# A change to a kernel

A Trainium2 kernel in Tile. Each change is traced through the code before it is run; then its result is given, and at the end why.

## The inputs

From the reference program:

~~~python
D_MODEL = 2048
BATCH = 1
SEQ = 256
DEPTH = 1
SWA_Q_HEADS = 16
SWA_KV_HEADS = 2
SWA_HEAD_DIM = 64
SWA_WINDOW = 128
GDN_HEADS = 4
GDN_HEAD_DIM = 128
GDN_CONV = 4
GDN_CHUNK = 64
N_MEM = 256
XA_HEADS = 4
XA_HEAD_DIM = 128
D_FF = 4 * D_MODEL
N_BRANCH = 3
RMS_EPS = 1e-6
L2_EPS = 1e-6
SWA_Q_W = SWA_Q_HEADS * SWA_HEAD_DIM
SWA_KV_W = SWA_KV_HEADS * SWA_HEAD_DIM
GDN_W = GDN_HEADS * GDN_HEAD_DIM
XA_W = XA_HEADS * XA_HEAD_DIM
IN_SPLITS = (SWA_Q_W, SWA_KV_W, SWA_KV_W, 3 * GDN_W, GDN_HEADS, GDN_HEADS, GDN_W, XA_W, N_BRANCH * D_MODEL)
IN_WIDTH = sum(IN_SPLITS)
kernel_name = 'hybrid_swa_sink_gdn_memxattn_relu2_block'
_drawn_inputs = setup_inputs
def setup_inputs(seed: int = 0) -> dict:
    key = jax.random.key(seed)
    ks = jax.random.split(key, 20)
    f32 = jnp.float32
    L, D = DEPTH, D_MODEL
    def nrm(k, shape, scale):
        return jax.random.normal(k, shape, f32) * scale
    x = nrm(ks[0], (BATCH, SEQ, D), 1.0)
    mem = nrm(ks[1], (BATCH, N_MEM, D), 1.0)
    g_mix = 1.0 + nrm(ks[2], (L, D), 0.02)
    w_in = nrm(ks[3], (L, D, IN_WIDTH), D ** -0.5)
    sinks = nrm(ks[4], (L, SWA_Q_HEADS), 0.5)
    conv_w = nrm(ks[5], (L, GDN_CONV, 3 * GDN_W), GDN_CONV ** -0.5)
    a_log = jnp.log(jax.random.uniform(ks[6], (L, GDN_HEADS), f32, 1.0, 16.0))
    dt = jnp.exp(jax.random.uniform(ks[7], (L, GDN_HEADS), f32, math.log(1e-3), math.log(1e-1)))
    dt_bias = dt + jnp.log(-jnp.expm1(-dt))
    gdn_norm_w = 1.0 + nrm(ks[8], (L, GDN_HEAD_DIM), 0.02)
    g_mem = 1.0 + nrm(ks[9], (L, D), 0.02)
    w_mem_kv = nrm(ks[10], (L, D, 2 * XA_W), D ** -0.5)
    w_swa_up = nrm(ks[11], (L, SWA_Q_W, D), SWA_Q_W ** -0.5)
    w_gdn_up = nrm(ks[12], (L, GDN_W, D), GDN_W ** -0.5)
    w_xa_up = nrm(ks[13], (L, XA_W, D), XA_W ** -0.5)
    w_out = nrm(ks[14], (L, D, D), D ** -0.5)
    g_mlp = 1.0 + nrm(ks[15], (L, D), 0.02)
    w_mlp_in = nrm(ks[16], (L, D, D_FF), D ** -0.5)
    w_mlp_out = nrm(ks[17], (L, D_FF, D), D_FF ** -0.5)
    g_final = 1.0 + nrm(ks[18], (D,), 0.02)
    return {'x': x, 'mem': mem, 'g_mix': g_mix, 'w_in': w_in, 'sinks': sinks, 'conv_w': conv_w,
            'a_log': a_log, 'dt_bias': dt_bias, 'gdn_norm_w': gdn_norm_w, 'g_mem': g_mem,
            'w_mem_kv': w_mem_kv, 'w_swa_up': w_swa_up, 'w_gdn_up': w_gdn_up, 'w_xa_up': w_xa_up,
            'w_out': w_out, 'g_mlp': g_mlp, 'w_mlp_in': w_mlp_in, 'w_mlp_out': w_mlp_out,
            'g_final': g_final}
def setup_inputs(seed=0):
    import zlib
    import numpy as np
    out = dict(_drawn_inputs(seed))
    spreads = {}
    factors = {'g_mix': 4.746,
     'sinks': 200.0,
     'gdn_norm_w': 23.003,
     'g_mem': 36.314,
     'g_mlp': 13.191,
     'g_final': 22.861}
    for name, (base, spread) in spreads.items():
        noise = np.random.default_rng([zlib.crc32(name.encode()), seed]).standard_normal(out[name].shape)
        drawn = base * np.exp(spread * noise) if base else spread * noise
        out[name] = __import__('jax').numpy.asarray(drawn.astype(out[name].dtype))
    for name, factor in factors.items():
        out[name] = (out[name] * factor).astype(out[name].dtype)
    return out
~~~

## The kernel

This version passes the check below.

~~~python
from collections import defaultdict, deque
from contextlib import ExitStack
import numpy as np
import concourse.bass as bass
import concourse.tile as tile
from concourse import mybir
from concourse._compat import with_exitstack
F32 = mybir.dt.float32
F32R = mybir.dt.float32r
AF = mybir.ActivationFunctionType
ALU = mybir.AluOpType
AX = mybir.AxisListType
P = 128
T = 256
NT = 2
D = 2048
KD = D // P
CH = 64
EPS = 1e-6
CW = 1024
KC = CW // 512
WKV = KC * 264
WMAX = max(CW, WKV)
RATE_A, RATE_B, RATE_C = 0.7, 0.45, 0.5
NEG = -1.0e30
RAW, SPL = 4, 4
AHEAD = 2
V_GMIX, V_GMEM, V_GMLP, V_GFIN, V_CONV, V_NORM, V_SINK, V_ALOG, V_DTB, V_END = (
    0, 16, 32, 48, 64, 112, 113, 129, 133, 137)
C_ID, C_PREV, C_CUR, C_CUM, C_BLK, C_DEC, C_LVL = range(7)
LEVELS = (1, 2, 4, 8, 16, 32)
C_END = C_LVL + len(LEVELS)
@with_exitstack
def tile_layer(ctx: ExitStack, tc: tile.TileContext, xT, memT, wmk, wmv, wq, wkv, wqc, wqkv, wz, wg, wua, wub, wuc, wo, w1, w2, vec, cst, outT):
    nc = tc.nc
    def pool(name, bufs, **kw):
        return ctx.enter_context(tc.tile_pool(name=name, bufs=bufs, **kw))
    keep = pool("keep", 1)
    wraw = pool("wraw", RAW)
    wspl = pool("wspl", SPL)
    ev = pool("ev", 6)
    small = pool("small", 2)
    psm = pool("psm", 8, space=bass.MemoryType.PSUM)
    vc_ = keep.tile([P, V_END], F32, name="vec_sb")
    cs_ = keep.tile([P, C_END, P], F32, name="cst_sb")
    def cst_blk(i):
        return cs_[:, i, :]
    ident = cst_blk(C_ID)
    ones_col = keep.tile([P, 1], F32, name="ones_col")
    nc.vector.memset(ones_col, 1.0)
    def col(i):
        return vc_[:, i:i + 1]
    def mm_bank():
        return psm.tile([P, 512], F32, name="mm")
    def sm_bank():
        return psm.tile([P, 512], F32, name="mm")
    def chunks(w, s, n, c0=0):
        return [w[s, c0 + c] for c in range(n)]
    NK = KD // KC
    stream = [*chunks(wmk, 0, NK), *chunks(wmv, 0, NK), *chunks(wq, 0, NK), *chunks(wq, 1, NK),
              *(wkv[c] for c in range(KD // KC)), *chunks(wqc, 0, NK)]
    for s in range(3):
        stream += chunks(wqkv, s, NK)
    stream += chunks(wz, 0, NK)
    for gate, up, n in ((0, wua, 8), (2, wuc, 4), (1, wub, 4)):
        for s in range(4):
            stream += chunks(wg, 4 * gate + s, NK) + chunks(up, s, n // KC)
    for s in range(4):
        stream += chunks(wo, s, NK)
    for q in range(4):
        for s in range(4):
            stream += chunks(w1, 4 * q + s, NK)
        for s in range(4):
            stream += chunks(w2, s, NK, c0=NK * q)
    before_dma, before_split, after = defaultdict(list), defaultdict(list), defaultdict(list)
    raws, parts, done = {}, {}, [0, 0, 0]
    def issue_dma(i):
        for f in before_dma[i]:
            f()
        src = stream[i]
        raws[i] = wraw.tile([P, WMAX], F32, name="raw")[:, :src.shape[-1]]
        nc.sync.dma_start(out=raws[i], in_=src)
    def issue_split(i):
        for f in before_split[i]:
            f()
        raw = raws.pop(i)
        w = raw.shape[-1]
        hi = wspl.tile([P, WMAX], F32R, name="whi")[:, :w]
        lo = wspl.tile([P, WMAX], F32R, name="wlo")[:, :w]
        parts[i] = hi, lo
        start(split(hi, lo, raw))
    def weights(ncols):
        i = done[2]
        while done[0] < min(len(stream), i + AHEAD + RAW):
            issue_dma(done[0])
            done[0] += 1
        while done[1] < min(len(stream), i + AHEAD + 1):
            issue_split(done[1])
            done[1] += 1
            if i == 0:
                flush()
        done[2] += 1
        return [t.rearrange("p (k c) -> p k c", c=ncols) for t in parts.pop(i)]
    def strip_w(k0, nk, acts, evac, nblk=4):
        banks = [mm_bank() for _ in range(nblk)]
        for k1 in range(k0, k0 + nk, KC):
            hi, lo = weights(512)
            last = k1 + KC == k0 + nk
            for b in range(nblk):
                cols = slice(b * P, (b + 1) * P)
                for i in range(KC):
                    k = k1 + i
                    nc.tensor.matmul(banks[b], lhsT=hi[:, i, cols], rhs=acts[:, k], start=(k == k0), stop=False)
                    nc.tensor.matmul(banks[b][:, :T], lhsT=lo[:, i, cols], rhs=acts[:, k, 0], start=False,
                                     stop=(last and i == KC - 1))
                if last:
                    start(evac(b, banks[b]))
                yield
    def mm_x(bank, acts, k, tt, hi, lo, first, last):
        tok = slice(tt * P, (tt + 1) * P)
        nc.tensor.matmul(bank, lhsT=acts[:, k, 0, tok], rhs=hi, start=first, stop=False)
        nc.tensor.matmul(bank, lhsT=acts[:, k, 0, tok], rhs=lo, start=False, stop=False)
        nc.tensor.matmul(bank, lhsT=acts[:, k, 1, tok], rhs=hi, start=False, stop=last)
    live = []
    def start(gen):
        if next(gen, live) is not live:
            live.append(gen)
    def advance():
        for gen in list(live):
            if next(gen, live) is live:
                live.remove(gen)
    def add_halves(out, bank):
        t = ev.tile([P, T], F32, name="half")
        nc.scalar.copy(out=t, in_=bank[:, T:])
        yield
        nc.vector.tensor_tensor(out=out, in0=bank[:, :T], in1=t, op=ALU.add)
    def split(hi, lo, src):
        nc.scalar.copy(out=hi, in_=src)
        yield
        nc.vector.tensor_tensor(out=lo, in0=src, in1=hi.bitcast(F32), op=ALU.subtract)
    def split_scaled(hi, lo, src, g):
        nc.scalar.activation(out=hi, in_=src, func=AF.Copy, scale=g)
        yield
        nc.vector.scalar_tensor_tensor(out=lo, in0=src, scalar=g, in1=hi.bitcast(F32),
                                       op0=ALU.mult, op1=ALU.subtract)
    half_neg = keep.tile([P, 8], F32, name="half_neg")
    nc.vector.memset(half_neg, -0.5)
    def rsqrt(out, in_, mul, n):
        t = small.tile([P, 8], F32, name="rs_t")
        nc.vector.tensor_scalar(out=t[:, :n], in0=in_, scalar1=mul, scalar2=EPS, op0=ALU.mult, op1=ALU.add)
        nc.gpsimd.tensor_tensor(out=out, in0=t[:, :n], in1=half_neg[:, :n], op=ALU.pow)
    def token_rstd(sums, rows, cols):
        ps = sm_bank()
        for tt in range(NT):
            for i, ss in enumerate(sums):
                nc.tensor.matmul(ps[:, tt:tt + 1], lhsT=ss[:, tt * P:(tt + 1) * P], rhs=ones_col,
                                 start=(i == 0), stop=(i == len(sums) - 1))
        yield
        rsqrt(cols, ps[:, :NT], 1.0 / D, NT)
        yield
        yield
        pr = sm_bank()
        for tt in range(NT):
            nc.tensor.matmul(pr[:, tt * P:(tt + 1) * P], lhsT=cols[:, tt:tt + 1].broadcast_to([P, P]),
                             rhs=ident, start=True, stop=True)
        yield
        nc.scalar.copy(out=rows, in_=pr[:, :T])
        return pr
    class Lane:
        def __init__(self, rate):
            self.rate, self.credit, self.gens = rate, 0.0, deque()
        def tick(self):
            self.credit += self.rate
            while self.credit >= 1.0:
                self.credit -= 1.0
                if self.gens:
                    self.hop()
        def hop(self):
            while self.gens and next(self.gens[0], live) is live:
                self.gens.popleft()
        def drain(self, gen=None):
            while self.gens and (gen is None or gen in self.gens):
                self.hop()
    jobs, convs = Lane(RATE_A), Lane(RATE_C)
    def run(strip):
        for _ in strip:
            advance()
            for f in after.pop(done[2] - 1, ()):
                start(f())
            convs.tick()
            jobs.tick()
    def flush(n=99):
        while live and n:
            advance()
            n -= 1
    def pipelined(tasks, every):
        slots = defaultdict(list)
        for i, t in enumerate(tasks):
            for j, f in enumerate(t):
                slots[every * i + j].append(f)
        for i in sorted(slots):
            for f in slots[i]:
                f()
                yield
    xs = keep.tile([P, KD, 2, T], F32R, name="xs")
    ys = keep.tile([P, KD, 2, T], F32R, name="ys")
    def transpose4(src_fn):
        ps = sm_bank()
        for i in range(4):
            nc.tensor.transpose(ps[:, i * P:(i + 1) * P], src_fn(i), ident)
        return as4(ps)
    def as4(ps):
        return ps.rearrange("p (k t) -> p k t", k=4)
    def y_block(kt0, tt):
        tok = slice(tt * P, (tt + 1) * P)
        return ys[:, kt0:kt0 + 4, 0, tok], ys[:, kt0:kt0 + 4, 1, tok]
    scope = ctx.enter_context(ExitStack())
    def scoped(name, bufs, **kw):
        return scope.enter_context(tc.tile_pool(name=name, bufs=bufs, **kw))
    nc.sync.dma_start(out=vc_, in_=vec)
    early = scoped("early", 1)
    kc = early.tile([P, 4, T], F32, name="kc")
    vmem = early.tile([P, NT, 512], F32, name="vmem")
    mem_scope = ctx.enter_context(ExitStack())
    mpool = mem_scope.enter_context(tc.tile_pool(name="mpool", bufs=1))
    ms = mpool.tile([P, KD, 2, T], F32R, name="ms")
    rstd_m = mpool.tile([P, T], F32, name="rstd_m")
    rcol_m = keep.tile([P, NT], F32, name="rcol_m")
    rstd = keep.tile([P, T], F32, name="rstd")
    rcol = keep.tile([P, NT], F32, name="rcol")
    ssum = keep.tile([P, T], F32, name="ssum")
    raw_x = keep.tile([P, 2, KD, T], F32, name="ys")
    mr, xr = raw_x[:, 0], raw_x[:, 1]
    def raw_in(dst, src, k0, n):
        nc.sync.dma_start(out=dst[:, k0:k0 + n, :], in_=src.rearrange("p (k t) -> p k t", t=T)[:, k0:k0 + n, :])
    def square4(src, part):
        sq = mpool.tile([P, 4, T], F32, name="sq4", bufs=1)
        nc.scalar.activation(out=sq, in_=src[:, part * 4:part * 4 + 4, :], func=AF.Square)
        return sq
    def mem_split(k):
        return split_scaled(ms[:, k, 0], ms[:, k, 1], mr[:, k], col(V_GMEM + k))
    acc = mpool.tile([P, 2, T], F32, name="acc_m")
    def mem_squares(part):
        sq = square4(mr, part)
        yield
        if part == 0:
            nc.gpsimd.tensor_tensor(out=acc, in0=sq[:, 0:2], in1=sq[:, 2:4], op=ALU.add)
        else:
            nc.gpsimd.tensor_tensor(out=acc, in0=acc, in1=sq[:, 0:2], op=ALU.add)
            nc.gpsimd.tensor_tensor(out=acc, in0=acc, in1=sq[:, 2:4], op=ALU.add)
        if part == 3:
            nc.gpsimd.tensor_tensor(out=acc[:, 0], in0=acc[:, 0], in1=acc[:, 1], op=ALU.add)
    def x_squares(part):
        sq = square4(xr, part)
        yield
        t = ssum if part == 0 else ev.tile([P, T], F32, name="half")
        nc.vector.tensor_reduce(out=t, in_=sq.rearrange("p k t -> p t k"), axis=AX.X, op=ALU.add)
        if part:
            nc.vector.tensor_tensor(out=ssum, in0=ssum, in1=t, op=ALU.add)
    def x_scale(k0, n):
        for k in range(k0, k0 + n):
            eng = nc.gpsimd if k % 2 else nc.vector
            eng.tensor_tensor(out=xr[:, k], in0=xr[:, k], in1=rstd, op=ALU.mult)
            yield
    def x_split(k):
        return split_scaled(xs[:, k, 0], xs[:, k, 1], xr[:, k], col(V_GMIX + k))
    def k_scale():
        nc.vector.tensor_tensor(out=kc, in0=kc, in1=rstd_m.unsqueeze(1).broadcast_to([P, 4, T]), op=ALU.mult)
        yield
    for i in range(NK):
        before_dma[i].append(lambda i=i: raw_in(mr, memT, KC * i, KC))
        for k in range(KC * i, KC * (i + 1)):
            before_split[i].append(lambda k=k: start(mem_split(k)))
    before_dma[12].append(lambda: nc.sync.dma_start(out=cs_, in_=cst.rearrange("p (c q) -> p c q", q=P)))
    for part in range(4):
        before_dma[7 + part].append(lambda part=part: raw_in(xr, xT, 4 * part, 4))
        after[2 + 2 * part].append(lambda part=part: mem_squares(part))
        after[6 + part].append(lambda part=part: x_squares(part))
        after[11 + part].append(lambda part=part: x_scale(4 * part, 4))
        for k in range(4 * part, 4 * part + 4):
            after[12 + part].append(lambda k=k: x_split(k))
    after[10].append(lambda: token_rstd([ssum], rstd, rcol))
    after[12].append(lambda: token_rstd([acc[:, 0]], rstd_m, rcol_m))
    after[15].append(k_scale)
    run(strip_w(0, KD, ms, lambda b, bank: add_halves(kc[:, b], bank)))
    def strip_mem_v():
        banks = [mm_bank() for _ in range(NT)]
        def put(tt):
            nc.scalar.activation(out=vmem[:, tt], in_=banks[tt], func=AF.Copy, scale=rcol_m[:, tt:tt + 1])
            yield
        for k0 in range(0, KD, KC):
            hi, lo = weights(512)
            for tt in range(NT):
                for i in range(KC):
                    k = k0 + i
                    mm_x(banks[tt], ms, k, tt, hi[:, i], lo[:, i], k == 0, k == KD - 1)
                    if i == KC - 1 and k == KD - 1:
                        start(put(tt))
                    yield
    run(strip_mem_v())
    flush()
    mem_scope.close()
    d4 = scoped("d4", 1)
    w2k = scoped("w2k", 2)
    sw = scoped("sw", 1)
    heads = keep.tile([P, KD, T], F32, name="res")
    qa = [heads[:, 0:4], heads[:, 4:8]]
    qc = heads[:, 8:12]
    kT = heads[:, 12]
    vA = heads[:, 13].rearrange("p (t c) -> p t c", t=NT)
    for s in range(2):
        run(strip_w(0, KD, xs, lambda b, bank: add_halves(qa[s][:, b], bank)))
    ab = sw.tile([P, NT, 8], F32, name="ab")
    def strip_kv():
        bk = mm_bank()
        bv = [mm_bank() for _ in range(NT)]
        def put(tt):
            nc.scalar.copy(out=vA[:, tt], in_=bv[tt][:, :P])
            nc.vector.tensor_copy(out=ab[:, tt], in_=bv[tt][:, P:136])
            yield
        for k0 in range(0, KD, KC):
            hi, lo = weights(264)
            last = k0 + KC == KD
            for i in range(KC):
                k = k0 + i
                nc.tensor.matmul(bk, lhsT=hi[:, i, :P], rhs=xs[:, k], start=(k == 0), stop=False)
                nc.tensor.matmul(bk[:, :T], lhsT=lo[:, i, :P], rhs=xs[:, k, 0], start=False, stop=(k == KD - 1))
            if last:
                start(add_halves(kT, bk))
            yield
            for tt in range(NT):
                for i in range(KC):
                    k = k0 + i
                    mm_x(bv[tt][:, :136], xs, k, tt, hi[:, i, P:], lo[:, i, P:], k == 0, k == KD - 1)
                if last:
                    start(put(tt))
            yield
    run(strip_kv())
    def swa():
        tasks = []
        def group(nb, kv, g0, nh, nk, st):
            rows = slice(kv * 64, kv * 64 + 64)
            mask = cst_blk(C_CUR) if nb == 0 else cs_[:, C_PREV:C_CUR + 1, :].rearrange("p a b -> p (a b)")
            h0 = V_SINK + kv * 8 + g0
            my = {}
            def scores():
                if g0 == 0:
                    st["rs"] = small.tile([P, 8], F32, name="rs")
                    st["es"] = small.tile([P, 8], F32, name="es")
                ps = sm_bank()
                for i in range(nh):
                    j = g0 + i
                    nc.tensor.matmul(ps[:, i * nk:(i + 1) * nk],
                                     lhsT=qa[j // 4][rows, j % 4, nb * P:(nb + 1) * P],
                                     rhs=kT[rows, :nk], start=True, stop=True)
                my["ps"] = ps
            def top():
                es = st["es"]
                s = my["s"] = w2k.tile([P, nh, nk], F32, name="s")
                nc.vector.scalar_tensor_tensor(out=s, in0=my["ps"].rearrange("p (h k) -> p h k", h=nh),
                                               scalar=0.125,
                                               in1=mask.unsqueeze(1).broadcast_to([P, nh, nk]),
                                               op0=ALU.mult, op1=ALU.add)
                mx = small.tile([P, 4], F32, name="mx")
                nc.vector.tensor_reduce(out=mx[:, :nh], in_=s, axis=AX.X, op=ALU.max)
                nc.vector.tensor_tensor(out=mx[:, :nh], in0=mx[:, :nh], in1=vc_[:, h0:h0 + nh], op=ALU.max)
                nm = my["nm"] = small.tile([P, 4], F32, name="nm")
                nc.vector.tensor_scalar(out=nm[:, :nh], in0=mx[:, :nh], scalar1=-1.0, scalar2=None, op0=ALU.mult)
                nc.vector.tensor_tensor(out=es[:, g0:g0 + nh], in0=vc_[:, h0:h0 + nh], in1=nm[:, :nh], op=ALU.add)
            def exps():
                s, nm = my["s"], my["nm"]
                for i in range(nh):
                    nc.scalar.activation(out=s[:, i], in_=s[:, i], func=AF.Exp, bias=nm[:, i:i + 1],
                                         accum_out=st["rs"][:, g0 + i:g0 + i + 1])
            def turn():
                sv = my["s"].rearrange("p h (b k) -> p (h b) k", k=P)
                my["tp"] = transpose4(lambda i: sv[:, i])
            def turned():
                my["pt"] = w2k.tile([P, 4, P], F32, name="pt")
                nc.scalar.copy(out=my["pt"], in_=my["tp"])
            def values():
                if g0 == 0:
                    st["py"] = sm_bank()
                for i in range(nh):
                    j = g0 + i
                    for kb in range(nb + 1):
                        nc.tensor.matmul(st["py"][:, j * 64:(j + 1) * 64], lhsT=my["pt"][:, i * (nb + 1) + kb],
                                         rhs=vA[:, kb, rows], start=(kb == 0), stop=(kb == nb))
            def norm():
                rs, es = st["rs"], st["es"]
                nc.scalar.activation(out=es, in_=es, func=AF.Exp)
                nc.vector.tensor_tensor(out=rs, in0=rs, in1=es, op=ALU.add)
                nc.vector.reciprocal(out=rs, in_=rs)
                y = st["y"] = w2k.tile([P, 8, 64], F32, name="y")
                nc.vector.tensor_tensor(out=y, in0=st["py"].rearrange("p (h d) -> p h d", h=8),
                                        in1=rs.unsqueeze(2).broadcast_to([P, 8, 64]), op=ALU.mult)
            def put():
                yf = st["y"].rearrange("p (b h) d -> p b (h d)", h=2)
                my["tp"] = transpose4(lambda i: yf[:, i])
            def high():
                my["y"] = y_block(kv * 4, nb)
                nc.scalar.copy(out=my["y"][0], in_=my["tp"])
            def low():
                nc.vector.tensor_tensor(out=my["y"][1], in0=my["tp"], in1=my["y"][0].bitcast(F32), op=ALU.subtract)
            return [scores, top, exps, turn, turned, values] + ([norm, put, high, low] if g0 + nh == 8 else [])
        for nb in range(NT):
            nh, nk = (4, P) if nb == 0 else (2, 2 * P)
            for kv in range(2):
                st = {}
                for g0 in range(0, 8, nh):
                    tasks.append(group(nb, kv, g0, nh, nk, st))
        return pipelined(tasks, 3)
    job_a = swa()
    jobs.gens.append(job_a)
    run(strip_w(0, KD, xs, lambda b, bank: add_halves(qc[:, b], bank)))
    def cross():
        sc = P ** -0.5
        tasks = []
        def group(tt, h0, st):
            my = {}
            def scores():
                if h0 == 0:
                    st["rs"] = small.tile([P, 4], F32, name="rsc")
                ps = sm_bank()
                for i in range(2):
                    nc.tensor.matmul(ps[:, i * T:(i + 1) * T], lhsT=qc[:, h0 + i, tt * P:(tt + 1) * P],
                                     rhs=kc[:, h0 + i], start=True, stop=True)
                my["ps"] = ps.rearrange("p (h k) -> p h k", h=2)
            def top():
                psv = my["ps"]
                nm = my["nm"] = small.tile([P, 4], F32, name="nm")
                nc.vector.tensor_reduce(out=nm[:, :2], in_=psv, axis=AX.X, op=ALU.max)
                nc.vector.tensor_scalar(out=nm[:, :2], in0=nm[:, :2], scalar1=-sc, scalar2=None, op0=ALU.mult)
            def exps():
                s = my["s"] = w2k.tile([P, 2, T], F32, name="s")
                for i in range(2):
                    nc.scalar.activation(out=s[:, i], in_=my["ps"][:, i], func=AF.Exp, scale=sc,
                                         bias=my["nm"][:, i:i + 1],
                                         accum_out=st["rs"][:, h0 + i:h0 + i + 1])
            def turn():
                sv = my["s"].rearrange("p h (b k) -> p (h b) k", k=P)
                my["tp"] = transpose4(lambda i: sv[:, i])
            def turned():
                my["pt"] = w2k.tile([P, 4, P], F32, name="pt")
                nc.scalar.copy(out=my["pt"], in_=my["tp"])
            def values():
                if h0 == 0:
                    st["py"] = sm_bank()
                for i in range(2):
                    h = h0 + i
                    for mt in range(NT):
                        nc.tensor.matmul(st["py"][:, h * P:(h + 1) * P], lhsT=my["pt"][:, 2 * i + mt],
                                         rhs=vmem[:, mt, h * P:(h + 1) * P], start=(mt == 0), stop=(mt == 1))
            def norm():
                rs = st["rs"]
                nc.vector.reciprocal(out=rs, in_=rs)
                y = st["y"] = w2k.tile([P, 4, P], F32, name="y")
                nc.vector.tensor_tensor(out=y, in0=as4(st["py"]), in1=rs.unsqueeze(2).broadcast_to([P, 4, P]),
                                        op=ALU.mult)
            def put():
                my["tp"] = transpose4(lambda i: st["y"][:, i])
            def high():
                my["y"] = y_block(8, tt)
                nc.scalar.copy(out=my["y"][0], in_=my["tp"])
            def low():
                nc.vector.tensor_tensor(out=my["y"][1], in0=my["tp"], in1=my["y"][0].bitcast(F32), op=ALU.subtract)
            return [scores, top, exps, turn, turned, values] + ([norm, put, high, low] if h0 == 2 else [])
        for tt in range(NT):
            st = {}
            for h0 in range(0, 4, 2):
                tasks.append(group(tt, h0, st))
        return pipelined(tasks, 3)
    job_c = cross()
    jobs.gens.append(job_c)
    qkv = [None] * 3
    def conv_evac(s):
        pad = ev.tile([P, 4, T + 4], F32, name="sg", bufs=1)
        nc.gpsimd.memset(pad[:, :, :3], 0.0)
        out = qkv[s]
        def taps():
            for b in range(4):
                nc.scalar.activation(out=out[:, b], in_=pad[:, b, 0:T], func=AF.Copy,
                                     scale=col(V_CONV + s * 4 + b))
            yield
            for i in range(1, 4):
                for b in range(4):
                    nc.vector.scalar_tensor_tensor(out=out[:, b], in0=pad[:, b, i:i + T],
                                                   scalar=col(V_CONV + 12 * i + s * 4 + b),
                                                   in1=out[:, b], op0=ALU.mult, op1=ALU.add)
                    yield
            nc.scalar.activation(out=out, in_=out, func=AF.Silu)
            yield
        def put(b, bank):
            yield from add_halves(pad[:, b, 3:T + 3], bank)
            if b == 3:
                convs.gens.append(taps())
        return put
    for s in range(3):
        qkv[s] = d4.tile([P, 4, T], F32, name=f"qkv{s}")
        run(strip_w(0, KD, xs, conv_evac(s)))
    zs = d4.tile([P, 4, T], F32, name="zs")
    def z_evac(b, bank):
        yield from add_halves(zs[:, b], bank)
        if b == 3:
            yield
            nc.scalar.activation(out=zs, in_=zs, func=AF.Silu)
    run(strip_w(0, KD, xs, z_evac))
    def sm8(name):
        return sw.tile([P, NT, 4], F32, name=name)
    def bc(a, n=P):
        return a.unsqueeze(2).broadcast_to([P, 4, n])
    def delta():
        beta, g, gc, gt, eg, ekd, bg, tmp, tmp2, tmp3 = (sm8(n) for n in (
            "beta", "g", "gc", "gt", "eg", "ekd", "bg", "tmp", "tmp2", "tmp3"))
        gl = sw.tile([P, 4, 4], F32, name="gl")
        eA = sw.tile([P, 4], F32, name="eA")
        nc.scalar.activation(out=beta, in_=ab[:, :, 4:8], func=AF.Sigmoid)
        dtb = vc_[:, V_DTB:V_DTB + 4].unsqueeze(1).broadcast_to([P, NT, 4])
        nc.vector.tensor_tensor(out=tmp, in0=ab[:, :, 0:4], in1=dtb, op=ALU.add)
        nc.vector.tensor_scalar(out=tmp2, in0=tmp, scalar1=-1.0, scalar2=None, op0=ALU.mult)
        nc.vector.tensor_tensor(out=tmp2, in0=tmp, in1=tmp2, op=ALU.min)
        nc.scalar.activation(out=tmp2, in_=tmp2, func=AF.Exp)
        nc.vector.tensor_scalar(out=tmp3, in0=tmp2, scalar1=1.0, scalar2=None, op0=ALU.add)
        nc.vector.tensor_scalar(out=gt, in0=tmp3, scalar1=-1.0, scalar2=None, op0=ALU.add)
        nc.vector.tensor_tensor(out=tmp2, in0=tmp2, in1=gt, op=ALU.subtract)
        nc.vector.reciprocal(out=gt, in_=tmp3)
        nc.vector.tensor_tensor(out=tmp2, in0=tmp2, in1=gt, op=ALU.mult)
        nc.scalar.activation(out=tmp3, in_=tmp3, func=AF.Ln)
        nc.vector.tensor_tensor(out=tmp2, in0=tmp2, in1=tmp3, op=ALU.add)
        nc.vector.scalar_tensor_tensor(out=tmp, in0=tmp, scalar=0.0, in1=tmp2, op0=ALU.max, op1=ALU.add)
        nc.scalar.activation(out=eA, in_=vc_[:, V_ALOG:V_ALOG + 4], func=AF.Exp)
        nc.vector.scalar_tensor_tensor(out=g, in0=tmp, scalar=-1.0,
                                       in1=eA.unsqueeze(1).broadcast_to([P, NT, 4]), op0=ALU.mult, op1=ALU.mult)
        ps = sm_bank()
        for tt in range(NT):
            nc.tensor.matmul(ps[:, tt * 4:tt * 4 + 4], lhsT=cst_blk(C_CUM), rhs=g[:, tt], start=True, stop=True)
            nc.tensor.matmul(ps[:, 8 + tt * 4:12 + tt * 4], lhsT=cst_blk(C_BLK), rhs=g[:, tt], start=True, stop=True)
            for c in range(2):
                i = 2 * tt + c
                nc.tensor.matmul(ps[:, 16 + i * 4:20 + i * 4],
                                 lhsT=cst_blk(C_BLK)[:, CH * c:CH * c + 1].broadcast_to([P, P]), rhs=g[:, tt],
                                 start=True, stop=True)
        nc.vector.tensor_copy(out=gc.rearrange("p a b -> p (a b)"), in_=ps[:, 0:8])
        nc.vector.tensor_copy(out=gt.rearrange("p a b -> p (a b)"), in_=ps[:, 8:16])
        nc.scalar.activation(out=gl.rearrange("p a b -> p (a b)"), in_=ps[:, 16:32], func=AF.Exp)
        nc.scalar.activation(out=eg, in_=gc, func=AF.Exp)
        nc.vector.tensor_tensor(out=ekd, in0=gt, in1=gc, op=ALU.subtract)
        nc.scalar.activation(out=ekd, in_=ekd, func=AF.Exp)
        nc.vector.tensor_tensor(out=bg, in0=beta, in1=eg, op=ALU.mult)
        nc.vector.tensor_scalar(out=gc, in0=gc, scalar1=-1.0, scalar2=None, op0=ALU.mult)
        yield
        def pair(t):
            v = t.rearrange("p a b -> p (a b)").rearrange("p (t h c) -> p t h c", t=2, h=4)
            return v[:, 0], v[:, 1]
        kbg, kdec = pair(early.tile([P, 4, T], F32, name="kc"))
        vb, qhT = pair(early.tile([P, NT, 512], F32, name="vmem"))
        qdT, khT = pair(d4.tile([P, 4, T], F32, name="qdkh"))
        DT, LT = pair(d4.tile([P, 4, T], F32, name="dtlt"))
        AT = d4.tile([P, 4, P], F32, name="at")
        r = sw.tile([P, 2, 4], F32, name="r")
        ssq = sw.tile([P, 2, 4], F32, name="ssq")
        S = sw.tile([P, 4, P], F32, name="S")
        idb = ident.unsqueeze(1).broadcast_to([P, 4, P])
        for tt in range(NT):
            tok = slice(tt * P, (tt + 1) * P)
            for which in range(3):
                ps = sm_bank()
                pv = ps.rearrange("p (h d) -> p h d", h=4)
                for h in range(4):
                    nc.tensor.transpose(pv[:, h], qkv[which][:, h, tok], ident)
                yield
                if which == 2:
                    nc.vector.tensor_tensor(out=vb, in0=pv, in1=bc(beta[:, tt]), op=ALU.mult)
                    continue
                sq = w2k.tile([P, 4, P], F32, name="s")
                nc.scalar.activation(out=sq, in_=pv, func=AF.Square)
                yield
                nc.vector.tensor_reduce(out=ssq[:, which], in_=sq, axis=AX.X, op=ALU.add)
                yield
                rsqrt(r[:, which], ssq[:, which], 1.0, 4)
                yield
                yield
                n = w2k.tile([P, 4, P], F32, name="y")
                if which == 0:
                    nc.vector.tensor_scalar(out=r[:, 0], in0=r[:, 0], scalar1=P ** -0.5, scalar2=None, op0=ALU.mult)
                nc.vector.tensor_tensor(out=n, in0=pv, in1=bc(r[:, which]), op=ALU.mult)
                yield
                if which == 0:
                    n2 = w2k.tile([P, 4, P], F32, name="pt")
                    nc.gpsimd.tensor_tensor(out=n2, in0=n, in1=bc(eg[:, tt]), op=ALU.mult)
                    tp = transpose4(lambda i: n[:, i])
                    yield
                    nc.scalar.copy(out=qhT, in_=tp)
                    yield
                    tp = transpose4(lambda i: n2[:, i])
                    yield
                    nc.scalar.copy(out=qdT, in_=tp)
                else:
                    nc.gpsimd.tensor_tensor(out=kbg, in0=n, in1=bc(bg[:, tt]), op=ALU.mult)
                    nc.gpsimd.tensor_tensor(out=kdec, in0=n, in1=bc(ekd[:, tt]), op=ALU.mult)
                    tp = transpose4(lambda i: n[:, i])
                    yield
                    nc.scalar.copy(out=khT, in_=tp)
            pr = sm_bank()
            for h in range(4):
                nc.tensor.matmul(pr[:, h * P:(h + 1) * P], lhsT=g[:, tt, h:h + 1].broadcast_to([P, P]),
                                 rhs=cst_blk(C_CUM), start=True, stop=True)
            yield
            for h in range(4):
                nc.vector.scalar_tensor_tensor(out=DT[:, h], in0=pr[:, h * P:(h + 1) * P],
                                               scalar=gc[:, tt, h:h + 1], in1=cst_blk(C_DEC),
                                               op0=ALU.add, op1=ALU.add)
            yield
            nc.scalar.activation(out=DT, in_=DT, func=AF.Exp)
            yield
            pk = sm_bank()
            pb = sm_bank()
            for h in range(4):
                nc.tensor.matmul(pk[:, h * P:(h + 1) * P], lhsT=khT[:, h], rhs=khT[:, h], start=True, stop=True)
                nc.tensor.matmul(pb[:, h * P:(h + 1) * P], lhsT=beta[:, tt, h:h + 1].broadcast_to([P, P]),
                                 rhs=ident, start=True, stop=True)
            yield
            nc.vector.tensor_tensor(out=LT, in0=as4(pk), in1=DT, op=ALU.mult)
            nc.vector.tensor_tensor(out=LT, in0=as4(pb), in1=LT, op=ALU.mult)
            yield
            pq = sm_bank()
            for h in range(4):
                nc.tensor.matmul(pq[:, h * P:(h + 1) * P], lhsT=khT[:, h], rhs=qhT[:, h], start=True, stop=True)
            yield
            nc.vector.tensor_tensor(out=AT, in0=as4(pq), in1=DT, op=ALU.mult)
            yield
            Tm, Um = DT, khT
            for li, s in enumerate(LEVELS):
                lvl = cst_blk(C_LVL + li).unsqueeze(1).broadcast_to([P, 4, P])
                ct = w2k.tile([P, 4, P], F32, name="y")
                nc.gpsimd.tensor_tensor(out=ct, in0=LT, in1=lvl, op=ALU.mult)
                if s == 1:
                    nc.gpsimd.tensor_tensor(out=Um, in0=idb, in1=ct, op=ALU.subtract)
                    yield
                    yield
                else:
                    first = Tm.rearrange("p h (b two s) -> p h b two s", two=2, s=s)[:, :, :, 0, :]
                    yield
                    pm = sm_bank()
                    for h in range(4):
                        nc.tensor.matmul(pm[:, h * CH:(h + 1) * CH], lhsT=ct[:, h], rhs=first[:, h],
                                         start=True, stop=True)
                    yield
                    m1 = w2k.tile([P, 4, CH], F32, name="pt")
                    nc.scalar.copy(out=m1, in_=pm[:, :T].rearrange("p (h c) -> p h c", h=4))
                    yield
                    pn = sm_bank()
                    for h in range(4):
                        nc.tensor.matmul(pn[:, h * CH:(h + 1) * CH], lhsT=Um[:, h], rhs=m1[:, h],
                                         start=True, stop=True)
                    yield
                    for h in range(4):
                        nc.vector.tensor_tensor(out=first[:, h], in0=first[:, h],
                                                in1=pn[:, h * CH:(h + 1) * CH].rearrange("p (b s) -> p b s", s=s),
                                                op=ALU.subtract)
                    yield
                src, dst = (Um, Tm) if s == 1 else (Tm, Um)
                tp = transpose4(lambda i: src[:, i])
                yield
                nc.scalar.copy(out=dst, in_=tp)
            u, wT, vn = Tm, qhT, LT
            pu, pw = sm_bank(), sm_bank()
            for h in range(4):
                nc.tensor.matmul(pu[:, h * P:(h + 1) * P], lhsT=Um[:, h], rhs=vb[:, h], start=True, stop=True)
                nc.tensor.matmul(pw[:, h * P:(h + 1) * P], lhsT=kbg[:, h], rhs=Um[:, h], start=True, stop=True)
            yield
            nc.vector.tensor_copy(out=u, in_=as4(pu))
            nc.scalar.copy(out=wT, in_=as4(pw))
            yield
            po = sm_bank()
            for c in range(2):
                i, rows = 2 * tt + c, slice(c * CH, (c + 1) * CH)
                if i == 0:
                    nc.vector.tensor_copy(out=vn[rows], in_=u[rows])
                else:
                    pw = sm_bank()
                    for h in range(4):
                        nc.tensor.matmul(pw[rows, h * P:(h + 1) * P], lhsT=wT[:, h, rows], rhs=S[:, h],
                                         start=True, stop=True)
                    yield
                    nc.vector.tensor_tensor(out=vn[rows], in0=u[rows], in1=as4(pw[rows]), op=ALU.subtract)
                yield
                if i < 3:
                    pk = sm_bank()
                    for h in range(4):
                        nc.tensor.matmul(pk[:, h * P:(h + 1) * P], lhsT=kdec[rows, h], rhs=vn[rows, h],
                                         start=True, stop=True)
                for h in range(4):
                    o = po[rows, h * P:(h + 1) * P]
                    if i:
                        nc.tensor.matmul(o, lhsT=qdT[:, h, rows], rhs=S[:, h], start=True, stop=False)
                    nc.tensor.matmul(o, lhsT=AT[rows, h, rows], rhs=vn[rows, h], start=(i == 0), stop=True)
                yield
                if i == 0:
                    nc.vector.tensor_copy(out=S, in_=as4(pk))
                elif i < 3:
                    for h in range(4):
                        nc.vector.scalar_tensor_tensor(out=S[:, h], in0=S[:, h], scalar=gl[:, i, h:h + 1],
                                                       in1=pk[:, h * P:(h + 1) * P], op0=ALU.mult, op1=ALU.add)
                yield
            ov = as4(po)
            sq = w2k.tile([P, 4, P], F32, name="s")
            nc.scalar.activation(out=sq, in_=ov, func=AF.Square)
            s2 = sw.tile([P, 4], F32, name="s2")
            r2 = sw.tile([P, 4], F32, name="r2")
            yield
            nc.vector.tensor_reduce(out=s2, in_=sq, axis=AX.X, op=ALU.add)
            yield
            rsqrt(r2, s2, 1.0 / P, 4)
            yield
            yield
            on = w2k.tile([P, 4, P], F32, name="y")
            nc.vector.tensor_tensor(out=on, in0=ov, in1=bc(r2), op=ALU.mult)
            yield
            tp = transpose4(lambda i: on[:, i])
            yield
            yb = w2k.tile([P, 4, P], F32, name="pt")
            nc.vector.scalar_tensor_tensor(out=yb, in0=tp, scalar=col(V_NORM), in1=zs[:, :, tok],
                                           op0=ALU.mult, op1=ALU.mult)
            yield
            yield from split(*y_block(12, tt), yb)
            yield
    convs.drain()
    jobs.rate = RATE_B
    job_b = delta()
    jobs.gens.append(job_b)
    merged = [None]
    def merge_phase(branch, kt0, nk, job, last=None):
        for s in range(4):
            sg = ev.tile([P, 4, T], F32, name="sg", bufs=1)
            def gate_evac(b, bank, sg=sg):
                yield from add_halves(sg[:, b], bank)
                if b == 3:
                    yield
                    nc.scalar.activation(out=sg, in_=sg, func=AF.Sigmoid)
            def up_evac(b, bank, s=s, sg=sg):
                m = merged[0][:, 4 * s + b]
                t = ev.tile([P, T], F32, name="half")
                yield from add_halves(t, bank)
                yield
                if branch == 0:
                    nc.gpsimd.tensor_tensor(out=m, in0=t, in1=sg[:, b], op=ALU.mult)
                else:
                    nc.gpsimd.tensor_tensor(out=t, in0=t, in1=sg[:, b], op=ALU.mult)
                    yield
                    yield
                    nc.vector.tensor_tensor(out=m, in0=m, in1=t, op=ALU.add)
                if last is not None:
                    yield
                    yield from split(last[:, 4 * s + b, 0], last[:, 4 * s + b, 1], m)
            run(strip_w(0, KD, xs, gate_evac))
            for j in job:
                jobs.drain(j)
            if merged[0] is None:
                merged[0] = keep.tile([P, KD, T], F32, name="res")
            run(strip_w(kt0, nk, ys, up_evac))
    merge_phase(0, 0, 8, (job_a, job_c))
    merge_phase(1, 8, 4, (job_c,))
    jobs.drain()
    flush()
    scope.close()
    mpool = ctx.enter_context(tc.tile_pool(name="mpool2", bufs=1))
    mg = mpool.tile([P, KD, 2, T], F32R, name="mg")
    merge_phase(2, 12, 4, (job_b,), last=mg)
    h = keep.tile([P, KD, T], F32, name="res")
    for part in range(4):
        raw_in(h, xT, 4 * part, 4)
    def add_square(k):
        sq = ev.tile([P, T], F32, name="half")
        nc.scalar.activation(out=sq, in_=h[:, k], func=AF.Square)
        yield
        if k == 0:
            nc.gpsimd.tensor_copy(out=ssum, in_=sq)
        else:
            nc.gpsimd.tensor_tensor(out=ssum, in0=ssum, in1=sq, op=ALU.add)
    def add_to_h(k, bank):
        t = ev.tile([P, T], F32, name="half")
        nc.scalar.copy(out=t, in_=bank[:, T:])
        yield
        nc.gpsimd.tensor_tensor(out=t, in0=t, in1=h[:, k], op=ALU.add)
        yield
        yield
        nc.vector.tensor_tensor(out=h[:, k], in0=bank[:, :T], in1=t, op=ALU.add)
    ns = keep.tile([P, KD, 2, T], F32R, name="xs")
    for s in range(4):
        def out_evac(b, bank, s=s):
            k = 4 * s + b
            yield from add_to_h(k, bank)
            yield
            yield from split_scaled(ns[:, k, 0], ns[:, k, 1], h[:, k], col(V_GMLP + k))
            yield from add_square(k)
            if k == KD - 1:
                yield
                yield
                yield from token_rstd([ssum], rstd, rcol)
        run(strip_w(0, KD, mg, out_evac))
    for q in range(4):
        hid = keep.tile([P, KD, 2, T], F32R, name="ys")
        for s in range(4):
            def hid_evac(b, bank, s=s, hid=hid):
                k = 4 * s + b
                t = ev.tile([P, T], F32, name="half")
                yield from add_halves(t, bank)
                nc.vector.scalar_tensor_tensor(out=t, in0=t, scalar=0.0, in1=rstd, op0=ALU.max, op1=ALU.mult)
                yield
                nc.gpsimd.tensor_tensor(out=t, in0=t, in1=t, op=ALU.mult)
                yield
                yield
                yield from split(hid[:, k, 0], hid[:, k, 1], t)
            run(strip_w(0, KD, ns, hid_evac))
        for s in range(4):
            def mlp_evac(b, bank, q=q, s=s):
                k = 4 * s + b
                if q < 3 or s < 3:
                    yield from add_to_h(k, bank)
                else:
                    for c in (0, T):
                        nc.vector.tensor_tensor(out=h[:, k], in0=bank[:, c:c + T], in1=h[:, k], op=ALU.add)
                if q == 3:
                    yield
                    if k < KD - 1:
                        yield from add_square(k)
                        nc.scalar.activation(out=h[:, k], in_=h[:, k], func=AF.Copy, scale=col(V_GFIN + k))
            run(strip_w(0, KD, hid, mlp_evac))
    flush()
    k = KD - 1
    sq = ev.tile([P, T], F32, name="half")
    nc.scalar.activation(out=sq, in_=h[:, k], func=AF.Square)
    end = token_rstd([ssum, sq], rstd, rcol)
    while True:
        try:
            next(end)
        except StopIteration as e:
            row = e.value[:, :T]
            break
    ov = outT.rearrange("p (k t) -> p k t", t=T)
    def finish(eng, k0, n, by):
        v = h[:, k0:k0 + n]
        eng.tensor_tensor(out=v, in0=by.unsqueeze(1).broadcast_to([P, n, T]), in1=v, op=ALU.mult)
        nc.sync.dma_start(out=ov[:, k0:k0 + n], in_=v)
    finish(nc.vector, 0, 2, row)
    finish(nc.vector, 2, 4, row)
    finish(nc.gpsimd, 12, 2, rstd)
    nc.vector.scalar_tensor_tensor(out=h[:, k], in0=h[:, k], scalar=col(V_GFIN + k), in1=row, op0=ALU.mult, op1=ALU.mult)
    finish(nc.vector, 6, 4, row)
    finish(nc.vector, 14, 1, row)
    nc.sync.dma_start(out=ov[:, k:], in_=h[:, k:])
    finish(nc.vector, 10, 2, row)
def constants():
    i = np.arange(P)
    r, c = i[:, None], i[None, :]
    same = (r // CH) == (c // CH)
    blocks = [
        np.eye(P),
        np.where(c > r, 0.0, NEG),
        np.where(c <= r, 0.0, NEG),
        (r <= c) & same,
        same,
        np.where((c >= r) & same, 0.0, NEG),
    ]
    for s in LEVELS:
        blocks.append((r // (2 * s) == c // (2 * s)) & ((r // s) % 2 == 0) & ((c // s) % 2 == 1))
    out = np.stack([np.asarray(b, np.float32) for b in blocks], axis=1)
    return np.ascontiguousarray(out.reshape(P, -1))
def lay(w):
    k, n = w.shape
    return (w.reshape(k // (KC * P), KC, P, n // 512, 512).transpose(3, 0, 2, 1, 4)
            .reshape(n // 512, k // (KC * P), P, CW))
def by_partition(v):
    return v.reshape(-1, P).T
def kernel(**inputs):
    import concourse.bacc as _bacc
    from concourse.bass_utils import run_bass_kernel_spmd as _run
    f = {k: np.asarray(v) for k, v in inputs.items()}
    w_in = f["w_in"][0]
    at = np.cumsum([0, 1024, 128, 128, 1536, 4, 4, 512, 512, 6144])
    qa, ka, va, qkvb, a_b, b_b, z_b, q_c, gates = (w_in[:, at[i]:at[i + 1]] for i in range(9))
    qa = qa.reshape(D, 2, 8, 64).transpose(0, 2, 1, 3).reshape(D, 1024)
    wkv = np.concatenate([ka, va, a_b, b_b], axis=1).reshape(-1, KC, P, 264).transpose(0, 2, 1, 3).reshape(-1, P, WKV)
    mkv = f["w_mem_kv"][0]
    tT = lambda a: a[0].T.reshape(KD, P, T).transpose(1, 0, 2).reshape(P, KD * T)
    rep = lambda v: np.broadcast_to(v[None, :], (P, v.shape[0]))
    vec = np.concatenate([
        by_partition(f["g_mix"][0]), by_partition(f["g_mem"][0]), by_partition(f["g_mlp"][0]),
        by_partition(f["g_final"]), by_partition(f["conv_w"][0].reshape(-1)), by_partition(f["gdn_norm_w"][0]),
        rep(f["sinks"][0]), rep(f["a_log"][0]), rep(f["dt_bias"][0]),
    ], axis=1)
    arrays = {
        "xT": tT(f["x"]), "memT": tT(f["mem"]), "wmk": lay(mkv[:, :512]), "wmv": lay(mkv[:, 512:]),
        "wq": lay(qa), "wkv": wkv, "wqc": lay(q_c), "wqkv": lay(qkvb), "wz": lay(z_b),
        "wg": lay(gates), "wua": lay(f["w_swa_up"][0]), "wub": lay(f["w_gdn_up"][0]), "wuc": lay(f["w_xa_up"][0]),
        "wo": lay(f["w_out"][0]), "w1": lay(f["w_mlp_in"][0]), "w2": lay(f["w_mlp_out"][0]),
        "vec": vec, "cst": constants(),
    }
    nc = _bacc.Bacc("TRN2", target_bir_lowering=False, num_devices=1)
    feed, args = {}, []
    for name, a in arrays.items():
        a = np.ascontiguousarray(a)
        feed[f"in_{name}"] = a
        args.append(nc.dram_tensor(f"in_{name}", a.shape, mybir.dt.from_np(a.dtype), kind="ExternalInput").ap())
    args.append(nc.dram_tensor("outT", (P, KD * T), F32, kind="ExternalOutput").ap())
    with tile.TileContext(nc) as tc, tc.manual_schedule():
        tile_layer(tc, *args)
    r = _run(nc, [feed], core_ids=[0])
    o = np.asarray(r.results[0]["outT"])
    return np.ascontiguousarray(o.reshape(P, KD, T).transpose(2, 1, 0).reshape(1, T, D))
~~~

## The check

Each version is built for the chip and then run in the instruction-level simulator with its race detector on. The run must end, and the outputs must be finite and agree with the reference within bounds. A version can fail by a data race, a semaphore race, a deadlock, NaN or inf, wrong values, a read of memory that it has not written, or a refusal by the build. The simulator fills memory that was never written with NaN and refuses most reads of bytes that still belong to an earlier tile. Tile gives a tile its slot at its first write; tiles of one tag take their slots in the order in which the code first writes them, while other ready work may be reordered; a deadlock over slots is found when the kernel is built.

## Change 1, to the kernel above

~~~diff
--- before.py
+++ after.py
@@ -21,7 +21,7 @@
 KC = CW // 512
 WKV = KC * 264
 WMAX = max(CW, WKV)
-RATE_A, RATE_B, RATE_C = 0.7, 0.45, 0.5
+RATE_A, RATE_B, RATE_C = 0.95, 0.45, 0.5
 NEG = -1.0e30
 RAW, SPL = 4, 4
 AHEAD = 2
@@ -200,7 +200,8 @@
                 slots[every * i + j].append(f)
         for i in sorted(slots):
             for f in slots[i]:
-                f()
+                if f:
+                    f()
                 yield
     xs = keep.tile([P, KD, 2, T], F32R, name="xs")
     ys = keep.tile([P, KD, 2, T], F32R, name="ys")
@@ -234,7 +235,7 @@
     def raw_in(dst, src, k0, n):
         nc.sync.dma_start(out=dst[:, k0:k0 + n, :], in_=src.rearrange("p (k t) -> p k t", t=T)[:, k0:k0 + n, :])
     def square4(src, part):
-        sq = mpool.tile([P, 4, T], F32, name="sq4", bufs=1)
+        sq = mpool.tile([P, 4, T], F32, name="sq4", bufs=2)
         nc.scalar.activation(out=sq, in_=src[:, part * 4:part * 4 + 4, :], func=AF.Square)
         return sq
     def mem_split(k):
@@ -271,7 +272,9 @@
         before_dma[i].append(lambda i=i: raw_in(mr, memT, KC * i, KC))
         for k in range(KC * i, KC * (i + 1)):
             before_split[i].append(lambda k=k: start(mem_split(k)))
-    before_dma[12].append(lambda: nc.sync.dma_start(out=cs_, in_=cst.rearrange("p (c q) -> p c q", q=P)))
+    cv = cst.rearrange("p (c q) -> p c q", q=P)
+    before_dma[4].append(lambda: nc.sync.dma_start(out=cs_[:, :1], in_=cv[:, :1]))
+    before_dma[12].append(lambda: nc.sync.dma_start(out=cs_[:, 1:], in_=cv[:, 1:]))
     for part in range(4):
         before_dma[7 + part].append(lambda part=part: raw_in(xr, xT, 4 * part, 4))
         after[2 + 2 * part].append(lambda part=part: mem_squares(part))
@@ -402,7 +405,7 @@
                 nc.scalar.copy(out=my["y"][0], in_=my["tp"])
             def low():
                 nc.vector.tensor_tensor(out=my["y"][1], in0=my["tp"], in1=my["y"][0].bitcast(F32), op=ALU.subtract)
-            return [scores, top, exps, turn, turned, values] + ([norm, put, high, low] if g0 + nh == 8 else [])
+            return [scores, top, exps, None, turn, turned, values] + ([norm, put, high, low] if g0 + nh == 8 else [])
         for nb in range(NT):
             nh, nk = (4, P) if nb == 0 else (2, 2 * P)
             for kv in range(2):
@@ -464,7 +467,7 @@
                 nc.scalar.copy(out=my["y"][0], in_=my["tp"])
             def low():
                 nc.vector.tensor_tensor(out=my["y"][1], in0=my["tp"], in1=my["y"][0].bitcast(F32), op=ALU.subtract)
-            return [scores, top, exps, turn, turned, values] + ([norm, put, high, low] if h0 == 2 else [])
+            return [scores, top, exps, None, turn, turned, values] + ([norm, put, high, low] if h0 == 2 else [])
         for tt in range(NT):
             st = {}
             for h0 in range(0, 4, 2):
@@ -481,7 +484,7 @@
             for b in range(4):
                 nc.scalar.activation(out=out[:, b], in_=pad[:, b, 0:T], func=AF.Copy,
                                      scale=col(V_CONV + s * 4 + b))
-            yield
+                yield
             for i in range(1, 4):
                 for b in range(4):
                     nc.vector.scalar_tensor_tensor(out=out[:, b], in0=pad[:, b, i:i + T],
~~~

### Trace

1. The hunks in order:
 - `RATE_A` goes from 0.7 to 0.95: the jobs lane (swa, then cross) hops more often per strip yield.
 - `pipelined` skips a `None` entry but still yields for it.
 - `sq4` in `mpool` goes from `bufs=1` to `bufs=2`.
 - The load of `cs_` is split: block 0 at `before_dma[4]`, blocks 1 to 11 at `before_dma[12]`.
 - swa and cross task lists gain a `None` after `exps`, which moves `turn` and all later stages by one slot.
 - In `taps()`, the `yield` moves into the loop over b, so three more yields per conv group. It touches `pad` (tag `sg`, pool `ev`, `bufs=1`) and `qkv[s]`.

2. Space for `sq4`. The tile is 4*256*4 = 4096 B, so one more slot is 4096 B. Early-phase total per partition: keep about 90,816; wraw 16,896; wspl 33,792; ev 6,144 + 4,160; small about 384; early 8,192; mpool 32,768 + 1,024 + 8,192 + 2,048 = 44,032. The sum is about 204,824 B. The Trainium skill's SBUF page gives about 208 KiB usable, which leaves about 8 KiB. It fits.

3. Is `ident` loaded before use? `issue_dma(4)` falls in the first `weights` call (0 + AHEAD + RAW = 6 loads). `token_rstd` at `after[10]` is the first reader of `cst_blk(C_ID)`. Blocks 1 to 11 arrive with load 12, issued by `weights` at i = 7, while `mask` is first read in swa, after chunk 40. The two slices `[:, :1]` and `[:, 1:]` cover all 12 blocks with no overlap.

4. Does the `None` stage break slot lifetimes? Stages are now scores 0, top 1, exps 2, turn 4, turned 5, values 6, norm 7, put 8, high 9, low 10, offset 3 per task. Tag `s` has two slots: task i reads it last at 3i+4, and task i+2 writes at 3i+7. `pt` lives from 3i+5 to 3i+6. `es` of set 0 is last read at slot 10 (task 1's norm), and set 2 first writes at slot 13. `nm` is read at 3i+2 and replaced at 3i+7. All hold.

5. PSUM for swa: eight banks, four of them for the strip. Slot 12 holds task 1's put bank, `py` of set 1 and the scores of task 4: three. Slot 13 runs task 1's `low` first, then task 3's `turn`: three again. In cross, slot 11 holds the put bank, task 2's transpose and task 3's scores: three. None needs a fifth small bank.

6. Rate 0.95: swa has 12*7 + 4*4 = 100 steps, cross 4*7 + 2*4 = 36. From the qc strip to the z strip there are 160 yields, about 152 hops. Even with cross queued only after qc, both finish before `delta` is appended. `delta` rewrites tags `kc` and `vmem` after cross, as the lane is a deque served from the front. `jobs.drain(j)` still stands before `ys` is read and before `res` is renewed.

7. Now `taps`, by count. `strip_w` yields 4 * 8 = 32 times; the earlier strips give 32, 32, 32, 32, 24 and 32, all even, so with `RATE_C` 0.5 `convs` hops on even ticks. At the 32nd body of conv strip 0, `advance()` runs the last `add_halves` into `pad[:, 3]`, `convs.gens.append(taps())` follows, and `convs.tick()` makes hop 1 at once.
 Hop n then falls on tick 2(n-1) of strip 1. The old code had one hop for the four scalings and twelve for the VectorE taps, so its last read of `pad` was hop 13 at tick 24. Now there are four plus twelve: the last read (i = 3, b = 3) is hop 16, at tick 30.

8. Who takes the single `sg` slot next? `conv_evac(1)` makes a new `pad` and issues `nc.gpsimd.memset(pad[:, :, :3], 0.0)` before strip 1. The slot is free only when all readers of the old pad are done. That memset already came before the taps in the old code, but on GpSimd, where it can wait while VectorE proceeds with the taps.
 The VectorE writes into the new pad are the second halves of `add_halves(pad[:, b, 3:T + 3], bank)`. Evacuation b = 0 starts before yield 29, and its `nc.vector.tensor_tensor(out=out, ...)` is emitted by `advance()` in body 29.

9. Does a VectorE write to the new pad now precede a VectorE read of the old one? Body 29: the add into new pad b = 0. Body 30: the add for b = 1, then hop 16, the `scalar_tensor_tensor` reading old pad b = 3. Yes. The old hop 13 at tick 24 kept all reads ahead.
 Strip 2 is worse. `taps` of strip 1 gets its first hop at tick 2, since hop 17 of the previous group (the Silu) took tick 32. Hops 15 and 16 land on ticks 30 and 32, behind adds emitted at 29 to 32.

10. Consequence. The add at body 29 needs the `sg` slot; the slot needs hop 16 complete; hop 16 stands behind the add in VectorE's stream. The Trainium skill's PSUM page says the VectorE queue is strict FIFO, so in code order the add waits for an instruction queued behind it. Only a reordering at build that lifts the ready tap over the blocked add would break the cycle. The kernel is built under `tc.manual_schedule()`, which suggests code order per engine, though the printed lines do not define it.

11. The `sg` tiles of `merge_phase` come after `convs.drain()`, and their readers end early in the next strip, well before yield 29. `qkv` and `zs` are complete before `delta` reads them. Nothing else appears.

12. Weighing: data order, space, PSUM and the `cs_` split close. The one open fault is the single `sg` slot, where three extra hops carry the last taps past the next group's evacuation on the same engine. With engine streams kept in code order, this is a slot cycle found at build. With free reordering of ready work, the version would pass. A deadlock is the likelier forecast.

Verdict before the run: it deadlocks (chance of passing: 40 in 100).

### Result

The version deadlocked.

~~~text
DeadlockException: Deadlock detected!
Tile sg_1808 (needed by I-1809, InstMemset from kernel.py::481) is waiting for a slot of tag 'sg' (without tag= or offset=, a tile's tag is its name) of pool 'ev' (bufs=1); all of that tag's slots are held by sg_1511.
Tile raw_2167 (needed by I-2168, InstDMACopy from kernel.py::82) is waiting for a slot of tag 'raw' (without tag= or offset=, a tile's tag is its name) of pool 'wraw' (bufs=4); all of that tag's slots are held by raw_2000, raw_2041, raw_2077, raw_2132.
Tile mm_2130 (needed by I-2151, InstMatmult from kernel.py::113) is waiting for a slot of tag 'mm' (without tag= or offset=, a tile's tag is its name) of pool 'psm' (bufs=8); all of that tag's slots are held by mm_1810, mm_1811, mm_1812, mm_1813, mm_1977, mm_2064, mm_2128, mm_2129.
If the tiles on a line above must be live at the same time, raise bufs= for their tag or give some of them another tag.
  line 910, in kernel: with tile.TileContext(nc) as tc, tc.manual_schedule():
~~~

## Trying a fix

Steps 8 to 10 found it: `sg_1511` is strip 0's pad, `sg_1808` strip 1's, and `mm_1810` to `mm_1813` likely its unevacuated banks; the raw line follows. Sixteen hops must end before body 29. A higher `RATE_C` keeps the split scalings and costs no SBUF.

~~~diff
--- before.py
+++ after.py
@@ -22,5 +22,5 @@
 WKV = KC * 264
 WMAX = max(CW, WKV)
-RATE_A, RATE_B, RATE_C = 0.95, 0.45, 0.5
+RATE_A, RATE_B, RATE_C = 0.95, 0.45, 0.625
 NEG = -1.0e30
 RAW, SPL = 4, 4
~~~

At 0.625 a strip of 32 ticks gives exactly 20 hops, and earlier strips leave zero credit. Hop 1 stays on tick 32; hop 16 lands on tick 24 of the next strip, the `Silu` on 26, and the generator ends on 28, before the next `taps` is queued. Both later pads thus find `sg` free before body 29. No space is added. The remaining risk is a hidden fault in the shifted attention stages, whose small banks count at most four. Chance of passing: 88 in 100.

The patched version passed the check.

The run confirms the cause and that hops at 0.625 cure it; the patched version was not run on a chip. Dependencies are unchanged; taps run closer together than at 0.5, while each scaling keeps its own `yield`. The other hunks passed together, so none is proven alone. Another place, not run, is `bufs=2` on both `sg` lines, for 4,160 more bytes per partition.

## Why change 1 failed

A slot is freed only after the last use of the tile in it, so neither that use nor anything it waits for may stand, on any engine, behind an instruction that waits for the next tile in that slot. This follows from the code and the build's message, with streams kept in code order; strict FIFO is the Trainium skill's. Before the change, the last tap at tick 24 stood ahead of the first evacuation add at body 29.

On a chip. The build stops while the instructions are being ordered, so no program exists and nothing reaches a chip.

The trace in hindsight. Step 9 decided it, and the hop ticks of step 7 hold. Its "24" for the kv strip is 16, two yields in each of eight chunks, which is even too. Step 2 is false: "wraw 16,896" is 4 × 4,096 = 16,384, and "wspl 33,792" is 32,768. "The sum is about 204,824" is then about 202,880, leaving about 9,950 bytes, not "about 8 KiB"; it still fits. Step 10 left open whether code order is kept per engine; the deadlock shows that nothing lifted the tap over the blocked add. The patched version passes with `RATE_A` at 0.95, the `None` stages, the split `cs_` load, two `sq4` slots and the split scalings.

To carry over. When yields are added to a rate-driven background task that uses a single-slot tile, recount, on every engine the task uses, the tick of its last use against the first instruction there that waits for the next tile of that tag.
